# Start of the second layer: six PSUM banks for the turned rows, the first weight slots loaded and split before the overflow passes, and the sum of squares moved into the first mixer group

A Trainium2 kernel in raw Bass, reviewed for correctness before it was run.

## The reference

~~~python
import math
import jax, jax.numpy as jnp
from jax import lax
import numpy as np
D_MODEL = 2048
BATCH = 1
SEQ = 256
DEPTH = 2
CHUNK = 64
QBLOCK = 128
N_MIXERS = 2
N_SB_LAYERS = (DEPTH + 1) // 2
N_ML_LAYERS = DEPTH // 2
EPS = 1e-6
SB_HEADS = 16
SB_HEAD_DIM = D_MODEL // SB_HEADS
SB_WIDTH = SB_HEADS * SB_HEAD_DIM
ML_HEADS = 8
ML_QK_DIM = (D_MODEL // 2) // ML_HEADS
ML_V_DIM = D_MODEL // ML_HEADS
ML_QK_WIDTH = ML_HEADS * ML_QK_DIM
ML_V_WIDTH = ML_HEADS * ML_V_DIM
ML_IN_WIDTH = 2 * ML_QK_WIDTH + 2 * ML_V_WIDTH + 2 * ML_HEADS
N_GROUPS = 4
EXPERTS_PER_GROUP = 8
N_EXPERTS = N_GROUPS * EXPERTS_PER_GROUP
TOP_K = 2
EXPERT_FF = D_MODEL // 8
kernel_name = "hybrid_stickbreaking_mlstm_hmoe"
def rmsnorm(x, g):
    xf = x.astype(jnp.float32)
    y = xf * lax.rsqrt(jnp.mean(xf * xf, axis=-1, keepdims=True) + EPS)
    return (y * g.astype(jnp.float32)).astype(x.dtype)
def stick_breaking_mixer(h, w_in, w_out):
    B, S, _ = h.shape
    qkv = h @ w_in
    q, k, v = jnp.split(qkv, 3, axis=-1)
    to_heads = lambda a: a.reshape(B, S, SB_HEADS, SB_HEAD_DIM).transpose(0, 2, 1, 3).astype(jnp.float32)
    q = to_heads(q) * (SB_HEAD_DIM ** -0.5)
    k, v = to_heads(k), to_heads(v)
    outs = []
    for blk in range(S // QBLOCK):
        t0 = blk * QBLOCK
        kn = t0 + QBLOCK
        qb, kb, vb = q[:, :, t0:kn], k[:, :, :kn], v[:, :, :kn]
        z = jnp.einsum('bhqd,bhkd->bhqk', qb, kb)
        t_idx = t0 + jnp.arange(QBLOCK)[:, None]
        s_idx = jnp.arange(kn)[None, :]
        mask = s_idx < t_idx
        log_1m = jnp.where(mask, jax.nn.log_sigmoid(-z), 0.0)
        suffix = lax.cumsum(log_1m, axis=3, reverse=True) - log_1m
        A = jnp.where(mask, jnp.exp(jax.nn.log_sigmoid(z) + suffix), 0.0)
        outs.append(jnp.einsum('bhqk,bhkd->bhqd', A, vb))
    o = jnp.concatenate(outs, axis=2)
    o = o.transpose(0, 2, 1, 3).reshape(B, S, SB_WIDTH).astype(h.dtype)
    return o @ w_out
def _mlstm_chunk_step(carry, inp):
    C, n, m = carry
    qc, kc, vc, ic, fc = inp
    L = qc.shape[2]
    b = jnp.cumsum(fc, axis=-1)
    bL = b[..., -1]
    causal = jnp.tril(jnp.ones((L, L), dtype=bool))
    D = b[..., :, None] - b[..., None, :] + ic[..., None, :]
    D = jnp.where(causal, D, -1e30)
    m_inter = b + m[..., None]
    m_t = jnp.maximum(m_inter, jnp.max(D, axis=-1))
    W = jnp.einsum('bhtd,bhsd->bhts', qc, kc) * jnp.where(causal, jnp.exp(D - m_t[..., None]), 0.0)
    inter = jnp.exp(m_inter - m_t)
    num = inter[..., None] * jnp.einsum('bhtd,bhde->bhte', qc, C) + jnp.einsum('bhts,bhse->bhte', W, vc)
    den = inter * jnp.einsum('bhtd,bhd->bht', qc, n) + jnp.sum(W, axis=-1)
    h = num / jnp.maximum(jnp.abs(den), jnp.exp(-m_t))[..., None]
    key_log = bL[..., None] - b + ic
    m_new = jnp.maximum(bL + m, jnp.max(key_log, axis=-1))
    decay = jnp.exp(key_log - m_new[..., None])
    carry_scale = jnp.exp(bL + m - m_new)
    C_new = carry_scale[..., None, None] * C + jnp.einsum('bhs,bhsd,bhse->bhde', decay, kc, vc)
    n_new = carry_scale[..., None] * n + jnp.einsum('bhs,bhsd->bhd', decay, kc)
    return (C_new, n_new, m_new), h
def mlstm_mixer(h, w_in, b_i, b_f, g_head, w_out):
    B, S, _ = h.shape
    NC = S // CHUNK
    proj = (h @ w_in).astype(jnp.float32)
    q, k, v, o, i_raw, f_raw = jnp.split(
        proj, np.cumsum([ML_QK_WIDTH, ML_QK_WIDTH, ML_V_WIDTH, ML_V_WIDTH, ML_HEADS]).tolist(), axis=-1)
    i_log = i_raw + b_i.astype(jnp.float32)
    f_log = jax.nn.log_sigmoid(f_raw + b_f.astype(jnp.float32))
    def chunked(a, d):
        return a.reshape(B, NC, CHUNK, ML_HEADS, d).transpose(1, 0, 3, 2, 4)
    qc = chunked(q, ML_QK_DIM) * (ML_QK_DIM ** -0.5)
    kc = chunked(k, ML_QK_DIM)
    vc = chunked(v, ML_V_DIM)
    ic = i_log.reshape(B, NC, CHUNK, ML_HEADS).transpose(1, 0, 3, 2)
    fc = f_log.reshape(B, NC, CHUNK, ML_HEADS).transpose(1, 0, 3, 2)
    init = (jnp.zeros((B, ML_HEADS, ML_QK_DIM, ML_V_DIM), jnp.float32),
            jnp.zeros((B, ML_HEADS, ML_QK_DIM), jnp.float32),
            jnp.zeros((B, ML_HEADS), jnp.float32))
    _, hs = lax.scan(_mlstm_chunk_step, init, (qc, kc, vc, ic, fc))
    hs = hs.transpose(1, 0, 3, 2, 4).reshape(B, S, ML_HEADS, ML_V_DIM)
    hs = hs * lax.rsqrt(jnp.mean(hs * hs, axis=-1, keepdims=True) + EPS)
    hs = hs.reshape(B, S, ML_V_WIDTH) * g_head.astype(jnp.float32)
    out = (jax.nn.sigmoid(o) * hs).astype(h.dtype)
    return out @ w_out
def hierarchical_moe(h, w_group, b_group, w_expert, b_expert, w1, w3, w2):
    B, S, D = h.shape
    t = h.reshape(B * S, D)
    g_logits = (t @ w_group + b_group).astype(jnp.float32)
    p_group = jax.nn.softmax(g_logits, axis=-1)
    g_sel = jnp.argmax(g_logits, axis=-1)
    p_sel = jnp.take_along_axis(p_group, g_sel[:, None], axis=-1)
    e_logits = (t @ w_expert + b_expert).astype(jnp.float32).reshape(-1, N_GROUPS, EXPERTS_PER_GROUP)
    e_sel = jnp.take_along_axis(e_logits, g_sel[:, None, None], axis=1)[:, 0]
    top_v, top_i = lax.top_k(e_sel, TOP_K)
    w = jax.nn.softmax(top_v, axis=-1) * p_sel
    e_idx = g_sel[:, None] * EXPERTS_PER_GROUP + top_i
    gates = jnp.sum(jax.nn.one_hot(e_idx, N_EXPERTS, dtype=jnp.float32) * w[..., None], axis=1)
    hid = jax.nn.silu(jnp.einsum('td,edf->tef', t, w1)) * jnp.einsum('td,edf->tef', t, w3)
    hid = hid * gates[..., None].astype(hid.dtype)
    out = jnp.einsum('tef,efd->td', hid, w2)
    return out.reshape(B, S, D)
def setup_inputs(seed: int = 0) -> dict:
    key = jax.random.key(seed)
    ks = jax.random.split(key, 20)
    f32 = jnp.float32
    nrm = lambda k, shape, scale: jax.random.normal(k, shape, f32) * scale
    x = nrm(ks[0], (BATCH, SEQ, D_MODEL), 1.0)
    norm_mix = 1.0 + nrm(ks[1], (DEPTH, D_MODEL), 0.01)
    norm_ffn = 1.0 + nrm(ks[2], (DEPTH, D_MODEL), 0.01)
    norm_final = 1.0 + nrm(ks[3], (D_MODEL,), 0.01)
    sb_w_in = nrm(ks[4], (N_SB_LAYERS, D_MODEL, 3 * SB_WIDTH), D_MODEL ** -0.5)
    sb_w_out = nrm(ks[5], (N_SB_LAYERS, SB_WIDTH, D_MODEL), SB_WIDTH ** -0.5)
    ml_w_in = nrm(ks[6], (N_ML_LAYERS, D_MODEL, ML_IN_WIDTH), D_MODEL ** -0.5)
    ml_b_i = nrm(ks[7], (N_ML_LAYERS, ML_HEADS), 0.1)
    ml_b_f = jnp.linspace(3.0, 6.0, ML_HEADS, dtype=f32)[None, :] + nrm(ks[8], (N_ML_LAYERS, ML_HEADS), 0.1)
    ml_g_head = 1.0 + nrm(ks[9], (N_ML_LAYERS, ML_V_WIDTH), 0.01)
    ml_w_out = nrm(ks[10], (N_ML_LAYERS, ML_V_WIDTH, D_MODEL), ML_V_WIDTH ** -0.5)
    moe_w_group = nrm(ks[11], (DEPTH, D_MODEL, N_GROUPS), D_MODEL ** -0.5)
    moe_b_group = nrm(ks[12], (DEPTH, N_GROUPS), 0.01)
    moe_w_expert = nrm(ks[13], (DEPTH, D_MODEL, N_EXPERTS), D_MODEL ** -0.5)
    moe_b_expert = nrm(ks[14], (DEPTH, N_EXPERTS), 0.01)
    moe_w1 = nrm(ks[15], (DEPTH, N_EXPERTS, D_MODEL, EXPERT_FF), D_MODEL ** -0.5)
    moe_w3 = nrm(ks[16], (DEPTH, N_EXPERTS, D_MODEL, EXPERT_FF), D_MODEL ** -0.5)
    moe_w2 = nrm(ks[17], (DEPTH, N_EXPERTS, EXPERT_FF, D_MODEL), EXPERT_FF ** -0.5)
    return {"x": x, "norm_mix": norm_mix, "norm_ffn": norm_ffn, "norm_final": norm_final,
            "sb_w_in": sb_w_in, "sb_w_out": sb_w_out,
            "ml_w_in": ml_w_in, "ml_b_i": ml_b_i, "ml_b_f": ml_b_f, "ml_g_head": ml_g_head,
            "ml_w_out": ml_w_out,
            "moe_w_group": moe_w_group, "moe_b_group": moe_b_group,
            "moe_w_expert": moe_w_expert, "moe_b_expert": moe_b_expert,
            "moe_w1": moe_w1, "moe_w3": moe_w3, "moe_w2": moe_w2}
def reference(x, norm_mix, norm_ffn, norm_final, sb_w_in, sb_w_out,
              ml_w_in, ml_b_i, ml_b_f, ml_g_head, ml_w_out,
              moe_w_group, moe_b_group, moe_w_expert, moe_b_expert, moe_w1, moe_w3, moe_w2):
    for i in range(DEPTH):
        h = rmsnorm(x, norm_mix[i])
        j = i // N_MIXERS
        if i % N_MIXERS == 0:
            x = x + stick_breaking_mixer(h, sb_w_in[j], sb_w_out[j])
        else:
            x = x + mlstm_mixer(h, ml_w_in[j], ml_b_i[j], ml_b_f[j], ml_g_head[j], ml_w_out[j])
        h = rmsnorm(x, norm_ffn[i])
        x = x + hierarchical_moe(h, moe_w_group[i], moe_b_group[i], moe_w_expert[i], moe_b_expert[i],
                                 moe_w1[i], moe_w3[i], moe_w2[i])
    return rmsnorm(x, norm_final)
_drawn_inputs = setup_inputs
def setup_inputs(seed=0):
    import zlib
    import numpy as np
    out = dict(_drawn_inputs(seed))
    spreads = {}
    factors = {'norm_final': 34.599,
     'ml_b_i': 64.0,
     'ml_g_head': 13.208,
     'moe_b_group': 2.768,
     'moe_b_expert': 2.706}
    for name, (base, spread) in spreads.items():
        noise = np.random.default_rng([zlib.crc32(name.encode()), seed]).standard_normal(out[name].shape)
        drawn = base * np.exp(spread * noise) if base else spread * noise
        out[name] = __import__('jax').numpy.asarray(drawn.astype(out[name].dtype))
    for name, factor in factors.items():
        out[name] = (out[name] * factor).astype(out[name].dtype)
    return out
~~~

## The kernel before

This version passed the check below.

Parts that the change does not touch are left out, as marked.

~~~python
from contextlib import ExitStack
import numpy as np
import concourse.bass as bass
from concourse import mybir
F32 = mybir.dt.float32
F32R = mybir.dt.float32r
I32 = mybir.dt.int32
ALU = mybir.AluOpType
ACT = mybir.ActivationFunctionType
AX = mybir.AxisListType.X
P = 128
D = 2048
T = 256
TB = T // P
KT = D // P
EPS = 1e-6
SB_HEADS, SB_DH = 16, 128
ML_HEADS, ML_DQ, ML_DV = 8, 128, 256
GROUPS, PER_GROUP = 4, 8
EXPERTS = GROUPS * PER_GROUP
FF = D // 8
ROUTER = GROUPS + EXPERTS
CAP = 32
QUAD = P // CAP
NQUAD = EXPERTS // QUAD
SLOTS = 12
HILO = 3
SLOT = 2048
COLS = 512
CSLOT = 4
TRI = 384
CLAMP = 40.0
SBG = 4
MLG = 2
NGROUP = 4
GATE_M = 5 * ML_HEADS
SMALL_LOADS = 4 + 2 * (KT // 4) + 4
XC = D // COLS
BANKS = ["T0", "T1", "A0", "A1", "G0", "G1", "S0", "S1"]
ARENA = 7280
RAW = 3
MIX_SLOTS = 12 * NGROUP + 16
OUT_ORDER = [(0, 0), (0, 1), (0, 2), (1, 0), (1, 1), (1, 2), (0, 3), (1, 3),
             (2, 0), (2, 1), (2, 2), (2, 3), (3, 0), (3, 1), (3, 2), (3, 3)]
SB_STEPS = [(2, "score", 0), (6, "score", 1), (14, "suffix", 0), (18, "suffix", 1),
            (20, "score", 2), (26, "out", 0), (28, "score", 3), (30, "out", 1),
            (38, "suffix", 2), (42, "suffix", 3), (50, "out", 2), (54, "out", 3)]
FIRST_STEPS = [(1 + n, "squares", n) for n in range(8)] + [(13, "rstd", 0), (17, "row", 0)]
ROUTER_STEPS = [(66, "turn", 0), (74, "turn", 1), (82, "logits", 0), (90, "logits", 1), (104, "turn", 2),
                (114, "logits", 2), (130, "turn", 3), (131, "logits", 3)]
ML_STEPS = [(0, "score", 0), (4, "sigmoid", 0), (8, "score", 1), (12, "num", 0), (20, "gate", 0),
            (27, "num", 1), (29, "sigmoid", 1), (36, "gate", 1), (39, "join", 0), (54, "join", 1)]
GATE_STEPS = [(1, "rstd", 0), (7, "row", 0), (11, "gates", 0), (34, "columns", 0)] + [(66 + 3 * n, "spread", n) for n in range(8)]
def schedule(steps, slots, ends, scale=1.0, more=()):
    found = [(8 * (j - 2), 0, "split", j) for j in range(2, slots)]
    found += [(int(at * scale), 1 + n / 100, name, k) for n, (at, name, k) in enumerate(steps)]
    found += [(at, 0.5, "chunk", c) for c, at in enumerate(ends)]
    found += [(at, 2, name, k) for at, name, k in more]
    return [(at, name, k) for at, _, name, k in sorted(found)]
GROUP_ENDS = (32, 64, 96)
OUT_ENDS = (56, 64, 96, 128)
SCHEDULES = {}
for _layer, _steps in ((0, SB_STEPS), (1, ML_STEPS)):
    SCHEDULES[_layer, "first"] = schedule(GATE_STEPS if _layer else FIRST_STEPS, 14, GROUP_ENDS)
    SCHEDULES[_layer, "group"] = schedule(_steps, 14, GROUP_ENDS)
    SCHEDULES[_layer, "out"] = schedule(_steps, 16, OUT_ENDS, 0.75, ROUTER_STEPS)
def bank_uses():
    total = {b: 0 for b in BANKS}
    first = {}
    def phase(name, **n):
        first[name] = dict(total)
        for k, v in n.items():
            for b in BANKS:
                if b == k or b[0] == k:
                    total[b] += v
    phase("scales", S0=1)
    for layer in (0, 1):
        phase(("norm_mix", layer), T=2, A=2)
        phase(("row", layer), T1=1)
        if layer:
            phase(("gates", layer), T=1, A=ML_HEADS // 2)
        phase(("mix", layer), G=2 * NGROUP, S=NGROUP, T=(3 if layer else 2) * NGROUP, A=(1 if layer else 2) * NGROUP)
        phase(("out", layer), G=2, S=2)
        phase(("norm_ffn", layer), A=XC, T0=1)
        phase(("route", layer), G0=1)
        phase(("gather", layer), G=2)
        phase(("moe", layer), G=5 * NQUAD - 2, A=2 * NQUAD, T=2 * NQUAD, S=4 * NQUAD)
    return first
def build(nc, x_in, norm_mix, norm_ffn, norm_final, sb_w_in, sb_w_out, ml_w_in, ml_b_i, ml_b_f,
          ml_g_head, ml_w_out, moe_w_group, moe_b_group, moe_w_expert, moe_b_expert,
# ... lines 91 to 93 left out
    with ctx:
# ... lines 95 to 102 left out
        def sem(name):
            return ctx.enter_context(nc.semaphore(name))
        KB = 1024
# ... lines 106 to 207 left out
        psum = {b: ctx.enter_context(nc.psum_tensor(f"psum_{b}", [P, 512], F32)) for b in BANKS}
# ... lines 209 to 260 left out
        extra_ready = sem("extra_ready")
        disp_gated = sem("disp_gated")
        silu_exp = sem("silu_exp")
        exp_taken = sem("exp_taken")
        hid_ready = sem("hid_ready")
        over = [{n: sem(f"over_{n}_{layer}") for n in (
            "slots", "rows_filled", "rows", "spread_filled", "spread", "w_loaded", "w_used", "acc",
            "turned", "exp", "hid", "y", "scattered", "done")} for layer in (0, 1)]
        out_ready = sem("out_ready")
        out_stored = sem("out_stored")
        block = ctx.enter_context(nc.Block())
        def turned_bank(layer, u):
            bank = BANKS[u % 4]
            return bank, first_use["norm_mix", layer][bank] + u // 4
        def group_bank(c, b):
            return f"{'GSG'[c]}{b}"
        def chunk_filled(layer, i, c, b):
            bank = group_bank(c, b)
            return filled[bank], i * (1 if c == 1 else 2) + (first_use["mix", layer][bank] + c // 2 + 1)
        def out_filled(layer, c, b):
            bank = f"{'GS'[c % 2]}{b}"
            return filled[bank], first_use["out", layer][bank] + c // 2 + 1
        def value_chunk(layer):
            return 1 if layer else 2
        def value_parts(layer, i, b):
            c = value_chunk(layer)
# ... lines 287 to 295 left out
        def split_was_read(layer, i, j):
# ... lines 297 to 307 left out
            return split_read, i * 9 + (layer * (9 * NGROUP + 12) + 3 * c + j % 4 + 1)
        def split_hi(act, layer, i, j):
            n = mix_slot(layer, i, j)
            former = layer * -(-(MIX_SLOTS - j % RAW) // RAW)
            act.wait_ge(raw_loaded[j % RAW], i * (16 * 12 // RAW) + 16 * (former + j // RAW + 1))
            if not (isinstance(i, int) and i == 0 and j < HILO):
                act.wait_ge(*split_was_read(layer, i, j - HILO))
            act.copy(w_hi[:, slot_place(j), :], ring[:, slot_place(j), :]).then_inc(hi_made, 1)
        def split_lo(dve, layer, i, j):
            dve.wait_ge(hi_made, mix_slot(layer, i, j) + 1)
            dve.tensor_tensor(w_lo[:, slot_place(j), :], ring[:, slot_place(j), :], w_hi[:, slot_place(j), :].bitcast(F32),
                              ALU.subtract).then_inc(lo_made, 1)
        def overflow_passes(eng, layer, expert, after=None):
            eng.wait_ge(extra_ready, layer + 1)
            extra = eng.value_load(extra_i[0:1, 0:1], min_val=0, max_val=T // CAP - 1)
# ... lines 323 to 333 left out
            unit, where = j // CSLOT, slot_at(j, first) // CSLOT
            if where == 3:
                return 16 * (layer + 1)
            former = layer * (2 * NQUAD - (where == 2))
            if first:
                return 16 * (former + (1 if unit < 3 else 2))
            return i * 32 + 16 * (former + {1: 1, 4: 2, 2: 1, 5: 2, 0: 0, 3: 1}[unit])
        def w13_tile(q, k, first):
            n = slot_at(4 * q + 2 * (k // 8), first)
            return slot_view(n, 2)[:, :, (k % 8) * FF:(k % 8 + 1) * FF]
        @block.sync
        def _(sp_eng):
            def mix_stream(layer, i):
                w = (ml_w_in if layer else sb_w_in)[0].rearrange("(k p) n -> p k n", p=P)
                for j in range(12):
                    c, k0 = j // CSLOT, 4 * (j % CSLOT)
                    if layer and isinstance(i, int) and i == 0 and j == 0:
                        sp_eng.wait_ge(*freed_moe(0, NQUAD - 1)[4])
                    elif not (isinstance(i, int) and i == 0 and j < RAW):
                        sp_eng.wait_ge(lo_made, mix_slot(layer, i, j) + (1 - RAW))
                    if layer and c == 0:
                        part, k8 = j // 2, 8 * (j % 2)
                        dst = ring[:, slot_place(j), :].rearrange("p (k n) -> p k n", k=8)
                        src = w[:, k8:k8 + 8, bass.ds(i * FF + part * ML_HEADS * ML_DQ, FF)]
                    else:
                        dst = ring[:, slot_place(j), :].rearrange("p (k n) -> p k n", k=4)
                        src = w[:, k0:k0 + 4, bass.ds(i * COLS + c * D, COLS)]
                    sp_eng.dma_start(dst, src).then_inc(raw_loaded[j % RAW], 16)
            def out_stream(layer):
                w = (ml_w_out if layer else sb_w_out)[0].rearrange("(k p) n -> p k n", p=P)
                for j, (c, n) in enumerate(OUT_ORDER):
                    sp_eng.wait_ge(lo_made, mix_slot(layer, NGROUP, j) + (1 - RAW))
                    sp_eng.dma_start(ring[:, slot_place(j), :].rearrange("p (k n) -> p k n", k=4),
                                     w[:, 4 * n:4 * n + 4, c * COLS:(c + 1) * COLS]).then_inc(raw_loaded[j % RAW], 16)
            def freed_moe(layer, i):
                base = first_use["moe", layer]
# ... lines 370 to 395 left out
            def overflow(layer):
                o = over[layer]
                def expert(k, e):
                    for half in range(2):
                        sp_eng.wait_ge(o["w_used"], k * 3 + (half + 1))
# ... lines 401 to 405 left out
                    src = moe_w2[layer].rearrange("e (k p) n -> k p e n", p=P)
                    for ft in range(2):
                        sp_eng.dma_start(over_w[:, ft:ft + 1, :], src[ft, :, bass.ds(e, 1), :]
                                         ).then_inc(o["w_loaded"], 16)
                overflow_passes(sp_eng, layer, expert)
            for n, w in ((0, norm_mix), (2, norm_ffn), (4, ml_g_head)):
                m = w.shape[0] * KT
                sp_eng.dma_start(scale_rows[n * KT:n * KT + m, :], w.rearrange("n (k p) -> (n k) p", p=P)
                                 ).then_inc(rows_loaded, 16)
            for b in range(TB):
                sp_eng.dma_start(x[:, b, :], x_in[0, b * P:(b + 1) * P, :]).then_inc(x_loaded[b], 16)
            for layer in (0, 1):
                mix_stream(layer, 0)
                with sp_eng.Fori(1, NGROUP) as g:
                    mix_stream(layer, g)
                out_stream(layer)
                attended = (filled["T1"], first_use["mix", layer]["T1"] + (3 if layer else 2) * NGROUP)
                last = len(OUT_ORDER) - RAW
                before = {SLOTS: attended, SLOTS + 1: attended}
                before.update((n, (lo_made, mix_slot(layer, NGROUP, last + n) + 1)) for n in range(RAW))
                before.update((RAW + n + m * HILO, split_was_read(layer, NGROUP, last + n))
                              for n in range(RAW) for m in range(2))
                before.update((j, out_filled(layer, 3, 1)) for j in range(RAW + 2 * HILO, SLOTS))
                before.update((j, (filled["T0"], first_use["norm_ffn", layer]["T0"] + 1)) for j in (SLOTS + 2, SLOTS + 3))
                moe_stream(layer, 0, before)
                with sp_eng.Fori(1, NQUAD) as i:
                    moe_stream(layer, i, {CSLOT * n: signal for n, signal in enumerate(freed_moe(layer, i - 1)[3:])})
                overflow(layer)
            for n in range(2 * TB):
                b, c = n // 2, slice((n % 2) * D // 2, (n % 2 + 1) * D // 2)
                sp_eng.wait_ge(out_ready, n + 1)
                sp_eng.dma_start(out[0, b * P:(b + 1) * P, c], h[:, b, c]).then_inc(out_stored, 16)
            sp_eng.wait_ge(out_stored, 16 * 2 * TB)
        @block.gpsimd
        def _(pool):
            def load_small(layer):
                s = small_loaded[layer]
                pool.dma_start(router_w[:, :, 0:GROUPS], moe_w_group[layer].rearrange("(k p) n -> p k n", p=P)).then_inc(s, 16)
                pool.dma_start(router_w[:, :, GROUPS:ROUTER], moe_w_expert[layer].rearrange("(k p) n -> p k n", p=P)).then_inc(s, 16)
                pool.dma_start(router_b[:, 0:GROUPS], moe_b_group[layer].partition_broadcast(P)).then_inc(s, 16)
# ... lines 446 to 509 left out
            for hd in range(ML_HEADS):
                pool.wait_ge(decay_exp, hd + 1)
                keep_causal(diagonals(decay[:, hd, :]), False).then_inc(decay_masked, 1)
            pool.wait_ge(filled["A1"], first_use["moe", 1]["A1"] + 2)
            pool.dma_start(last_scale[:, :], norm_final.partition_broadcast(P)).then_inc(last_scale_loaded, 16)
        @block.tensor
        def _(pe):
# ... lines 517 to 536 left out
            def rstd_rows(layer):
# ... lines 538 to 541 left out
                for b in range(TB):
                    last = mm(psum["T1"][:, b * P:(b + 1) * P], ones[:, :], diag[:, b, :], True, True)
                last.then_inc(filled["T1"], 1)
            def router_step(layer, step, c):
                base = first_use["norm_ffn", layer]
# ... lines 547 to 553 left out
                else:
# ... lines 555 to 563 left out
                    if c == XC - 1:
                        last.then_inc(filled["T0"], 1)
            def gates_logits():
                pe.wait_ge(gate_lo_made, 1)
# ... lines 568 to 570 left out
                for k in range(KT):
# ... lines 572 to 575 left out
                    last = mm(dst, lo, xT_hi[:, k, :], False, k == KT - 1)
                last.then_inc(filled["T0"], 1)
            def gates_turn():
                base = first_use["gates", 1]
# ... lines 580 to 582 left out
                for n, row in enumerate((g_u, g_em)):
                    for b in range(TB):
                        c = (n * TB + b) * ML_HEADS
                        last = pe.transpose(psum["T1"][:, c:c + ML_HEADS], row[:, b * P:(b + 1) * P],
                                            ident[0:ML_HEADS, 0:ML_HEADS])
                last.then_inc(filled["T1"], 1)
            def gates_spread(hd):
                bank = ("A0", "A1")[hd % 2]
# ... lines 591 to 683 left out
            def ml_step(g, step, k):
# ... lines 685 to 693 left out
                if step == "num":
# ... lines 695 to 701 left out
                    mm(psum["T1"][:, 0:ML_DV + 1], w[:, P:T], v_one[:, 0, k, :], True, False)
                    mm(psum["T1"][:, 0:ML_DV + 1], w[:, T:TRI], v_one[:, 1, k, :], False, True).then_inc(filled["T1"], 1)
                if step == "join":
                    pe.wait_ge(gated_ready, g * MLG + k + 1)
# ... lines 706 to 787 left out
            def fold_turn(bank, a):
                for c in range(4):
                    last = mm(psum[bank][:, c * CAP:(c + 1) * CAP], a[:, c * P:(c + 1) * P], fold[:, :], True, True)
                last.then_inc(filled[bank], 1)
            def quad(layer, i, more):
                base = first_use["moe", layer]
                first = isinstance(i, int) and i == 0
# ... lines 795 to 827 left out
                for half in range(2):
# ... lines 829 to 840 left out
                    for dc in (2 * half, 2 * half + 1):
                        g = f"G{dc % 2}"
                        pe.wait_ge(emptied[g], i * 5 + (base[g] + y0 + half + 1))
                        for b in range(TB):
                            s = f"S{b}"
                            claim(s, i * 4 + base[s] + dc)
                            mm(psum[s][:, :], spread[:, b, :], y[:, dc * COLS:(dc + 1) * COLS], True, True).then_inc(filled[s], 1)
            def experts(layer):
                pe.wait_ge(disp_ready, 2 * layer + 1)
# ... lines 850 to 858 left out
            def overflow(layer):
                o = over[layer]
                over_x = xe[:, 0:QUAD, :].rearrange("p k n -> p (k n)").rearrange("p (k s) -> p k s", s=CAP)
                def expert(k, e):
                    pe.wait_ge(o["slots"], k + 1)
                    for kt in range(KT):
                        for b in range(TB):
# ... lines 866 to 890 left out
                    pe.wait_ge(o["y"], k + 1)
                    pe.wait_ge(o["spread"], k + 1)
                    for dc in range(4):
                        for b in range(TB):
# ... lines 895 to 900 left out
            pe.transpose(psum["S0"][:, 0:5 * KT], scale_rows[0:5 * KT, :], ident[0:5 * KT, 0:5 * KT]
                         ).then_inc(filled["S0"], 1)
            for layer in (0, 1):
                if layer:
# ... lines 905 to 914 left out
        def _(act):
            act.preload_act_table_set("natural_log_exp_and_others")
            def sum_squares(b, c):
                act.activation(squares[:, :], x[:, b, c * COLS:(c + 1) * COLS], ACT.Square,
                               accum_out=sumsq_c[:, b, c:c + 1])
                act.drain()
            def rstd_seed_of(n):
                act.drain().then_inc(squares_done, 1)
                act.wait_ge(mean_ready, n + 1)
                act.activation(rstd[:, :], mean_eps[:, :], ACT.Ln)
                act.drain()
                act.activation(rstd[:, :], rstd[:, :], ACT.Exp, scale=-0.5).then_inc(rstd_seed, 1)
            def scaled_hi(layer):
                for u in range(KT // 2):
                    bank, n = turned_bank(layer, u)
                    act.wait_ge(filled[bank], n + 1)
                    for k in (0, 1):
                        last = act.activation(xT_hi[:, 2 * u + k, :], psum[bank][:, k * T:(k + 1) * T], ACT.Copy,
                                              scale=scales[:, layer, 2 * u + k:2 * u + k + 1])
                    last.then_inc(row_hi_made, 1)
                    if u in (1, 3):
                        split_hi(act, layer, 0, u // 2)
            def take_values(layer, i):
                if isinstance(i, int) and i == 0:
                    act.wait_ge(rstd_ready, 2 * layer + 1)
                bank, full, src, dst = value_parts(layer, i, 0)
                act.wait_ge(*full)
                act.activation(dst, src, ACT.Copy, scale=rstd[:, 0:1]).then_inc(emptied[bank], 1)
            def turn_copy(layer, c):
                act.wait_ge(filled["A0"], first_use["norm_ffn", layer]["A0"] + c + 1)
                act.copy(xT[:, 4 * c:4 * c + 2, :].rearrange("p k t -> p (k t)"), psum["A0"][:, :]).then_inc(emptied["A0"], 1)
            def sb_group(kind, g, i):
                base = first_use["mix", 0]
# ... lines 948 to 970 left out
                        act.wait_ge(suffix_summed, g * SBG + k + 1)
                        act.activation(prob[:, k % 2, :], psum[a][:, 0:TRI], ACT.Exp).then_inc(emptied[a], 1)
                        act.drain().then_inc(prob_exp, 1)
                    if step == "out":
                        act.wait_ge(filled[t], g * 2 + (base[t] + k // 2 + 1))
                        act.copy(o_hi[:, bass.ds(g * SBG + k, 1), :], psum[t][:, 0:T].unsqueeze(1)).then_inc(out_hi_made, 1)
            def ml_group(kind, g, i):
                base = first_use["mix", 1]
                for _, step, k in SCHEDULES[1, kind]:
                    t = f"T{k % 2}"
                    if step == "split":
                        split_hi(act, 1, i, k)
                    if step == "rstd":
                        rstd_seed_of(2)
                    if step == "turn":
                        turn_copy(1, k)
                    if step == "chunk" and kind != "out" and k == 1:
                        take_values(1, i)
                    if step == "chunk" and kind != "out" and k == 2:
                        for b in range(TB):
                            bank = group_bank(2, b)
                            act.wait_ge(*chunk_filled(1, i, 2, b))
                            act.activation(o_exp[:, b, :], psum[bank][:, :], ACT.Exp, scale=neg_rstd[:, b:b + 1]
                                           ).then_inc(emptied[bank], 1)
                    if step == "chunk" and kind == "out":
# ... lines 996 to 1027 left out
            def gates_decay(hd):
                if hd == 0:
                    act.wait_ge(emptied["T1"], first_use["gates", 1]["T1"] + 1)
                a = f"A{hd % 2}"
                act.wait_ge(filled[a], first_use["gates", 1][a] + hd // 2 + 1)
                act.activation(decay[:, hd, 0:T], psum[a][:, 0:T], ACT.Exp, bias=u_col[:, 0, hd:hd + 1])
                act.activation(decay[:, hd, T:TRI], psum[a][:, P:T], ACT.Exp, bias=u_col[:, 1, hd:hd + 1]
                               ).then_inc(emptied[a], 1)
                act.drain().then_inc(decay_exp, 1)
            def experts(layer):
                act.wait_ge(rstd_ready, 2 * layer + 2)
                for b in range(TB):
                    act.activation(h[:, b, :], x[:, b, :], ACT.Copy, scale=rstd[:, b:b + 1]).then_inc(h_ready, 1)
                act.wait_ge(group_shift, layer + 1)
                act.activation(gexp, gexp, ACT.Exp).then_inc(group_exp, 1)
                act.wait_ge(top2_gap, layer + 1)
                act.activation(dm, dm, ACT.Exp).then_inc(top2_exp, 1)
                def quad(i, more):
# ... lines 1046 to 1049 left out
                        act.wait_ge(exp_taken, i * QUAD + (layer * EXPERTS + q + 1))
                        act.activation(ex, psum[t][:, 0:2 * CAP], ACT.Exp, scale=-1.0).then_inc(silu_exp, 1)
                    for b in range(TB):
                        g = f"G{b}"
                        act.wait_ge(filled[g], i * 5 + (base[g] + 1))
                        act.copy(spread[:, b, :], psum[g][:, 0:P]).then_inc(emptied[g], 1)
                    for q in range(QUAD):
                        silu(q)
                    for dc in range(4):
                        g = f"G{dc % 2}"
                        act.wait_ge(filled[g], i * 5 + (base[g] + (3 if more else 1) + dc // 2 + 1))
                        act.copy(y[:, dc * COLS:(dc + 1) * COLS], psum[g][:, :]).then_inc(emptied[g], 1)
                        if not more and dc % 2:
                            for c, b in ((dc - 1, 0), (dc - 1, 1), (dc, 0), (dc, 1)):
                                act.wait_ge(emptied[f"S{b}"], base[f"S{b}"] + 4 * (NQUAD - 1) + c + 1)
                                sum_squares(b, c)
                with act.Fori(0, NQUAD - 1) as i:
                    quad(i, True)
                quad(NQUAD - 1, False)
            def overflow(layer):
                o = over[layer]
                def expert(k, e):
                    act.wait_ge(o["spread_filled"], k + 1)
                    act.copy(spread[0:CAP, :, :].rearrange("p b t -> p (b t)"), psum["G1"][0:CAP, 0:T]).then_inc(o["spread"], 1)
                    act.wait_ge(o["turned"], k + 1)
                    act.activation(ex, psum["T0"][:, 0:2 * CAP], ACT.Exp, scale=-1.0).then_inc(o["exp"], 1)
                    act.wait_ge(o["w_used"], k * 3 + 4)
                    for dc in range(4):
                        act.copy(y[0:CAP, dc * COLS:(dc + 1) * COLS], psum[("A1", "T1", "S0", "S1")[dc]][0:CAP, :])
                    act.drain().then_inc(o["y"], 1)
                def after():
                    act.wait_ge(o["done"], 1)
                    for b in range(TB):
                        for c in range(XC):
                            sum_squares(b, c)
                overflow_passes(act, layer, expert, after)
            act.wait_ge(scales_made, 1)
            for layer in (0, 1):
                group = ml_group if layer else sb_group
                scaled_hi(layer)
                group("first", None, 0)
                with act.Fori(1, NGROUP) as i:
                    group("group", i - 1, i)
                group("out", NGROUP - 1, NGROUP)
                rstd_seed_of(2 * layer + 1)
                experts(layer)
                overflow(layer)
            rstd_seed_of(4)
        @block.vector
        def _(dve):
# ... lines 1100 to 1107 left out
                dve.tensor_scalar(neg_rstd[:, :], rstd[:, :], -1.0, None, ALU.mult)
                dve.drain().then_inc(rstd_ready, 1)
            def scaled_lo(layer):
                for u in range(KT // 2):
                    bank, n = turned_bank(layer, u)
                    dve.wait_ge(row_hi_made, layer * KT // 2 + u + 1)
                    for k in (0, 1):
                        last = dve.scalar_tensor_tensor(
                            out=xT_lo[:, 2 * u + k, :], in0=psum[bank][:, k * T:(k + 1) * T],
                            scalar=scales[:, layer, 2 * u + k:2 * u + k + 1], in1=xT_hi[:, 2 * u + k, :].bitcast(F32),
                            op0=ALU.mult, op1=ALU.subtract)
                    last.then_inc(emptied[bank], 1)
                    if u == 1:
                        split_lo(dve, layer, 0, 0)
                dve.wait_ge(pool_lo_made, layer + 1)
                dve.sem_inc(lo_made, 1)
            def make_diag():
                for b in range(TB):
                    dve.tensor_scalar(diag[:, b, :], ident[:, :], rstd[:, b:b + 1], None, ALU.mult)
                dve.drain().then_inc(row_ready, 1)
            def take_row(layer):
                dve.wait_ge(filled["T1"], first_use["row", layer]["T1"] + 1)
                dve.tensor_copy(rstd_row, psum["T1"][:, 0:T]).then_inc(emptied["T1"], 1)
                dve.drain()
            def times_row(dst, bank, scale):
# ... lines 1133 to 1139 left out
            def take_chunk(layer, i, c):
                if c == value_chunk(layer):
                    bank, full, src, dst = value_parts(layer, i, 1)
                    dve.wait_ge(*full)
                    dve.tensor_scalar(dst, src, rstd[:, 1:2], None, ALU.mult).then_inc(emptied[bank], 1)
                elif c < 2:
                    for n in range(TB):
# ... lines 1147 to 1154 left out
            def common_step(layer, kind, step, k, i):
# ... lines 1156 to 1169 left out
                if step == "turn":
                    dve.wait_ge(filled["A1"], first_use["norm_ffn", layer]["A1"] + k + 1)
                    dve.tensor_copy(xT[:, 4 * k + 2:4 * k + 4, :].rearrange("p k t -> p (k t)"), psum["A1"][:, :]
                                    ).then_inc(emptied["A1"], 1)
            def refine(r_, v_, t_):
                dve.tensor_tensor(t_, r_, r_, ALU.mult)
# ... lines 1176 to 1182 left out
            def sb_group(kind, g, i):
                base = first_use["mix", 0]
                for _, step, k in SCHEDULES[0, kind]:
# ... lines 1186 to 1196 left out
                    if step == "score":
                        dve.wait_ge(filled[a], g * 2 + (base[a] + k // 2 + 1))
                        dve.tensor_scalar(soft[:, k % 2, :], psum[a][:, 0:TRI], CLAMP, None, ALU.min).then_inc(clipped, 1)
                        dve.wait_ge(softplus_log, g * SBG + k + 1)
                        dve.tensor_tensor(sp[:, k % 2, :], soft[:, k % 2, :], psum[a][:, 0:TRI], ALU.max)
# ... lines 1202 to 1276 left out
            def gates_early():
                pg = psum["T0"]
                dve.wait_ge(filled["T0"], first_use["gates", 1]["T0"] + 1)
                row = rstd_row[0:ML_HEADS]
                dve.tensor_tensor(g_y, pg[0:ML_HEADS, 0:T], row, ALU.mult)
                dve.tensor_copy(g_u, pg[GATE_M - ML_HEADS:GATE_M, 0:T]).then_inc(emptied["T0"], 1)
                dve.drain()
                dve.tensor_scalar(g_y, g_y, gate_b[:, 1:2], -1.0, ALU.add, ALU.mult)
                dve.tensor_tensor(g_u, g_u, row, ALU.mult)
                dve.drain()
                dve.tensor_scalar(g_clip, g_y, CLAMP, None, ALU.min).then_inc(gate_clip, 1)
                dve.wait_ge(gate_log, 1)
                dve.tensor_tensor(g_sp, g_clip, g_y, ALU.max)
# ... lines 1290 to 1303 left out
            def gates_cols():
                dve.wait_ge(filled["T1"], first_use["gates", 1]["T1"] + 1)
                pg = psum["T1"]
                w = TB * ML_HEADS
                dve.tensor_copy(u_col.rearrange("p b h -> p (b h)"), pg[:, 0:w])
                dve.tensor_copy(m_col.rearrange("p b h -> p (b h)"), pg[:, w:2 * w]).then_inc(emptied["T1"], 1)
            def add_chunk(layer, c):
                for b in range(TB):
# ... lines 1312 to 1317 left out
            def route(layer):
                base = first_use["route", layer]
                dve.tensor_scalar(rank, iota[:, 0:PER_GROUP], -1.0, float(PER_GROUP + 1), ALU.mult, ALU.add)
                dve.wait_ge(filled["T0"], first_use["norm_ffn", layer]["T0"] + 1)
                for b in range(TB):
                    last = dve.scalar_tensor_tensor(out=logits[:, b, :], in0=psum["T0"][:, b * ROUTER:(b + 1) * ROUTER],
                                                    scalar=rstd[:, b:b + 1], in1=router_b[:, :],
                                                    op0=ALU.mult, op1=ALU.add)
                last.then_inc(emptied["T0"], 1)
                dve.drain()
                gl = logits[:, :, 0:GROUPS]
# ... lines 1329 to 1398 left out
            def experts(layer):
                base = first_use["moe", layer]
                def take_rows(c, n):
                    g = f"G{c % 2}"
                    dve.wait_ge(filled[g], n + 1)
                    dve.tensor_tensor(xe[:, 4 * c:4 * c + 4, :], psum[g][:, :].rearrange("p (k n) -> p k n", k=4),
                                      wide(expert_scale[:, layer, 4 * c:4 * c + 4].unsqueeze(2), [P, 4, P]), ALU.mult
                                      ).then_inc(emptied[g], 1)
                def quad(i, more):
                    for b in range(TB):
                        dve.tensor_tensor(disp_g[:, b, :].rearrange("p (e s) -> p e s", e=QUAD),
# ... lines 1410 to 1416 left out
                    def silu(q):
                        t = f"T{q % 2}"
                        dve.wait_ge(silu_exp, i * QUAD + (layer * EXPERTS + q + 1))
                        dve.tensor_scalar(sg, ex, 1.0, None, ALU.add).then_inc(exp_taken, 1)
                        dve.drain()
                        dve.reciprocal(sg, sg)
# ... lines 1423 to 1438 left out
                    for dc in range(4):
                        for b in range(TB):
                            s = f"S{b}"
                            dve.wait_ge(filled[s], i * 4 + (base[s] + dc + 1))
                            xs = x[:, b, dc * COLS:(dc + 1) * COLS]
                            dve.tensor_tensor(xs, xs, psum[s][:, :], ALU.add).then_inc(emptied[s], 1)
                    dve.drain()
                for c in range(4):
                    take_rows(c, first_use["gather", layer][f"G{c % 2}"] + c // 2)
                dve.tensor_scalar(count_lt[:, :], thresholds[:, :], count_max[:, 0:1], None, ALU.is_lt)
                dve.drain()
                dve.tensor_reduce(extra_f[:, :], count_lt[:, :], AX, ALU.add)
                dve.drain()
                dve.tensor_copy(extra_i[:, :], extra_f[:, :])
                dve.drain().then_inc(extra_ready, 1)
                with dve.Fori(0, NQUAD - 1) as i:
                    quad(i, True)
                quad(NQUAD - 1, False)
                dve.drain()
            def overflow(layer):
                o = over[layer]
                dve.sem_inc(o["w_used"], 1)
                def expert(k, e):
                    for b in range(TB):
                        at = posm[:, b, bass.ds(e, 1)]
                        dve.tensor_scalar(at, at, -float(CAP), None, ALU.add)
                    dve.drain()
                    for b in range(TB):
                        dve.tensor_scalar(over_d[:, b, :], iota[:, :], posm[:, b, bass.ds(e, 1)], None, ALU.is_equal)
                    dve.drain()
                    for b in range(TB):
                        dve.tensor_scalar(over_g[:, b, :], over_d[:, b, :], gates[:, b, bass.ds(e, 1)], None, ALU.mult)
                    dve.drain().then_inc(o["slots"], 1)
                    dve.wait_ge(o["rows_filled"], k + 1)
                    over_x = xe[:, 0:QUAD, :].rearrange("p k n -> p (k n)").rearrange("p (k s) -> p k s", s=CAP)
# ... lines 1474 to 1476 left out
                    dve.wait_ge(o["w_used"], k * 3 + 3)
                    dve.tensor_copy(acc[:, 0, :], psum["A0"][:, :]).then_inc(o["acc"], 1)
                    dve.wait_ge(o["exp"], k + 1)
                    dve.tensor_scalar(sg, ex, 1.0, None, ALU.add)
# ... lines 1481 to 1492 left out
                    dve.drain()
                def after():
                    dve.drain().then_inc(o["done"], 1)
                overflow_passes(dve, layer, expert, after)
            dve.wait_ge(filled["S0"], 1)
            dve.tensor_copy(scales[:, :, :].rearrange("p n k -> p (n k)"), psum["S0"][:, 0:5 * KT]).then_inc(emptied["S0"], 1)
            dve.drain().then_inc(scales_made, 1)
            dve.wait_ge(ident_made, 1)
# ... lines 1501 to 1519 left out
_INS = ["x", "norm_mix", "norm_ffn", "norm_final", "sb_w_in", "sb_w_out", "ml_w_in", "ml_b_i", "ml_b_f",
        "ml_g_head", "ml_w_out", "moe_w_group", "moe_b_group", "moe_w_expert", "moe_b_expert",
        "moe_w1", "moe_w3", "moe_w2"]
def kernel(**inputs):
# ... lines 1524 to 1527 left out
    for name in _INS:
        a = np.ascontiguousarray(inputs[name])
        arrays[f"in_{name}"] = a
        args.append(nc.dram_tensor(f"in_{name}", a.shape, mybir.dt.from_np(a.dtype), kind="ExternalInput").ap())
    args.append(nc.dram_tensor("out_x", (1, T, D), F32, kind="ExternalOutput").ap())
# ... lines 1533 to 1536 left out
~~~

## The change

The change shortens the path from layer 0's experts to layer 1's mixer. The transposes of `x` rotate over six PSUM banks instead of four, so the tensor engine waits less for evacuation. Layer 1's first three raw weight slots are fetched before layer 0's overflow passes, and slot 0 is split into its high and low parts at the end of `experts(0)`. Layer 1's sum of squares leaves the tail of the expert loop and runs under the first group's matmuls, as layer 0's already does, with the `row`, `gates` and `columns` steps shifted ten positions later.

~~~diff
--- before.py
+++ after.py
@@ -49,9 +49,9 @@
 ROUTER_STEPS = [(66, "turn", 0), (74, "turn", 1), (82, "logits", 0), (90, "logits", 1), (104, "turn", 2),
                 (114, "logits", 2), (130, "turn", 3), (131, "logits", 3)]
 ML_STEPS = [(0, "score", 0), (4, "sigmoid", 0), (8, "score", 1), (12, "num", 0), (20, "gate", 0),
             (27, "num", 1), (29, "sigmoid", 1), (36, "gate", 1), (39, "join", 0), (54, "join", 1)]
-GATE_STEPS = [(1, "rstd", 0), (7, "row", 0), (11, "gates", 0), (34, "columns", 0)] + [(66 + 3 * n, "spread", n) for n in range(8)]
+GATE_STEPS = (FIRST_STEPS + [(21, "gates", 0), (44, "columns", 0)] + [(66 + 3 * n, "spread", n) for n in range(8)])
 def schedule(steps, slots, ends, scale=1.0, more=()):
     found = [(8 * (j - 2), 0, "split", j) for j in range(2, slots)]
     found += [(int(at * scale), 1 + n / 100, name, k) for n, (at, name, k) in enumerate(steps)]
     found += [(at, 0.5, "chunk", c) for c, at in enumerate(ends)]
@@ -74,9 +74,9 @@
                 if b == k or b[0] == k:
                     total[b] += v
     phase("scales", S0=1)
     for layer in (0, 1):
-        phase(("norm_mix", layer), T=2, A=2)
+        phase(("norm_mix", layer), T=2, A=1, S=1)
         phase(("row", layer), T1=1)
         if layer:
             phase(("gates", layer), T=1, A=ML_HEADS // 2)
         phase(("mix", layer), G=2 * NGROUP, S=NGROUP, T=(3 if layer else 2) * NGROUP, A=(1 if layer else 2) * NGROUP)
@@ -269,10 +269,10 @@
         out_ready = sem("out_ready")
         out_stored = sem("out_stored")
         block = ctx.enter_context(nc.Block())
         def turned_bank(layer, u):
-            bank = BANKS[u % 4]
-            return bank, first_use["norm_mix", layer][bank] + u // 4
+            bank = ("T0", "T1", "A0", "A1", "S0", "S1")[u % 6]
+            return bank, first_use["norm_mix", layer][bank] + u // 6
         def group_bank(c, b):
             return f"{'GSG'[c]}{b}"
         def chunk_filled(layer, i, c, b):
             bank = group_bank(c, b)
@@ -342,11 +342,11 @@
             n = slot_at(4 * q + 2 * (k // 8), first)
             return slot_view(n, 2)[:, :, (k % 8) * FF:(k % 8 + 1) * FF]
         @block.sync
         def _(sp_eng):
-            def mix_stream(layer, i):
+            def mix_stream(layer, i, slots=range(12)):
                 w = (ml_w_in if layer else sb_w_in)[0].rearrange("(k p) n -> p k n", p=P)
-                for j in range(12):
+                for j in slots:
                     c, k0 = j // CSLOT, 4 * (j % CSLOT)
                     if layer and isinstance(i, int) and i == 0 and j == 0:
                         sp_eng.wait_ge(*freed_moe(0, NQUAD - 1)[4])
                     elif not (isinstance(i, int) and i == 0 and j < RAW):
@@ -414,9 +414,11 @@
                                  ).then_inc(rows_loaded, 16)
             for b in range(TB):
                 sp_eng.dma_start(x[:, b, :], x_in[0, b * P:(b + 1) * P, :]).then_inc(x_loaded[b], 16)
             for layer in (0, 1):
-                mix_stream(layer, 0)
+                if layer == 0:
+                    mix_stream(layer, 0, range(RAW))
+                mix_stream(layer, 0, range(RAW, 12))
                 with sp_eng.Fori(1, NGROUP) as g:
                     mix_stream(layer, g)
                 out_stream(layer)
                 attended = (filled["T1"], first_use["mix", layer]["T1"] + (3 if layer else 2) * NGROUP)
@@ -429,8 +431,10 @@
                 before.update((j, (filled["T0"], first_use["norm_ffn", layer]["T0"] + 1)) for j in (SLOTS + 2, SLOTS + 3))
                 moe_stream(layer, 0, before)
                 with sp_eng.Fori(1, NQUAD) as i:
                     moe_stream(layer, i, {CSLOT * n: signal for n, signal in enumerate(freed_moe(layer, i - 1)[3:])})
+                if layer == 0:
+                    mix_stream(1, 0, range(RAW))
                 overflow(layer)
             for n in range(2 * TB):
                 b, c = n // 2, slice((n % 2) * D // 2, (n % 2 + 1) * D // 2)
                 sp_eng.wait_ge(out_ready, n + 1)
@@ -931,9 +935,9 @@
                     for k in (0, 1):
                         last = act.activation(xT_hi[:, 2 * u + k, :], psum[bank][:, k * T:(k + 1) * T], ACT.Copy,
                                               scale=scales[:, layer, 2 * u + k:2 * u + k + 1])
                     last.then_inc(row_hi_made, 1)
-                    if u in (1, 3):
+                    if u == 3 or (u == 1 and layer == 0):
                         split_hi(act, layer, 0, u // 2)
             def take_values(layer, i):
                 if isinstance(i, int) and i == 0:
                     act.wait_ge(rstd_ready, 2 * layer + 1)
@@ -979,8 +983,10 @@
                 for _, step, k in SCHEDULES[1, kind]:
                     t = f"T{k % 2}"
                     if step == "split":
                         split_hi(act, 1, i, k)
+                    if step == "squares":
+                        sum_squares(k // XC, k % XC)
                     if step == "rstd":
                         rstd_seed_of(2)
                     if step == "turn":
                         turn_copy(1, k)
@@ -1058,15 +1064,17 @@
                     for dc in range(4):
                         g = f"G{dc % 2}"
                         act.wait_ge(filled[g], i * 5 + (base[g] + (3 if more else 1) + dc // 2 + 1))
                         act.copy(y[:, dc * COLS:(dc + 1) * COLS], psum[g][:, :]).then_inc(emptied[g], 1)
-                        if not more and dc % 2:
+                        if layer and not more and dc % 2:
                             for c, b in ((dc - 1, 0), (dc - 1, 1), (dc, 0), (dc, 1)):
                                 act.wait_ge(emptied[f"S{b}"], base[f"S{b}"] + 4 * (NQUAD - 1) + c + 1)
                                 sum_squares(b, c)
                 with act.Fori(0, NQUAD - 1) as i:
                     quad(i, True)
                 quad(NQUAD - 1, False)
+                if layer == 0:
+                    split_hi(act, 1, 0, 0)
             def overflow(layer):
                 o = over[layer]
                 def expert(k, e):
                     act.wait_ge(o["spread_filled"], k + 1)
@@ -1081,9 +1089,9 @@
                     act.wait_ge(o["done"], 1)
                     for b in range(TB):
                         for c in range(XC):
                             sum_squares(b, c)
-                overflow_passes(act, layer, expert, after)
+                overflow_passes(act, layer, expert, after if layer else None)
             act.wait_ge(scales_made, 1)
             for layer in (0, 1):
                 group = ml_group if layer else sb_group
                 scaled_hi(layer)
@@ -1116,9 +1124,9 @@
                             out=xT_lo[:, 2 * u + k, :], in0=psum[bank][:, k * T:(k + 1) * T],
                             scalar=scales[:, layer, 2 * u + k:2 * u + k + 1], in1=xT_hi[:, 2 * u + k, :].bitcast(F32),
                             op0=ALU.mult, op1=ALU.subtract)
                     last.then_inc(emptied[bank], 1)
-                    if u == 1:
+                    if u == 1 and layer == 0:
                         split_lo(dve, layer, 0, 0)
                 dve.wait_ge(pool_lo_made, layer + 1)
                 dve.sem_inc(lo_made, 1)
             def make_diag():
@@ -1453,8 +1461,10 @@
                 dve.drain().then_inc(extra_ready, 1)
                 with dve.Fori(0, NQUAD - 1) as i:
                     quad(i, True)
                 quad(NQUAD - 1, False)
+                if layer == 0:
+                    split_lo(dve, 1, 0, 0)
                 dve.drain()
             def overflow(layer):
                 o = over[layer]
                 dve.sem_inc(o["w_used"], 1)
~~~

## The check

The check is the build for the chip, then a run in the instruction-level simulator with its race detector on. The run must end, and the outputs must be finite and agree with the reference within bounds. The ways it can end:

A. it passes
B. a data race: two accesses to the same memory (SBUF, PSUM or DRAM) that nothing orders, a PSUM bank conflict among them
C. a semaphore race: a wait that different increments can meet, or an increment or clear that is not ordered with a wait and can change what the wait sees
D. deadlock or hang: instructions wait on each other for ever, whether the build finds the cycle, the simulator stops, or the run times out
E. NaN or inf turns up in an output or on the way
F. wrong values: finite, but they differ from the reference by more than the check allows
G. a read of memory that was never written or still holds another tile's data, or an access out of bounds
H. the build refuses the kernel: no space, an operand or instruction that the hardware rules do not allow, or a check of the builder such as low-precision accumulation
I. the chip stops the program with an error

## The review, before the run

**PSUM counts.** Eight turns over six banks give T0 and T1 two uses each, and A0, A1, S0 and S1 one each. That matches `phase(("norm_mix", layer), T=2, A=1, S=1)`.
- In layer 0, S0 already has the scales use. Turn 4 therefore gets n=1, and ACT waits for `filled["S0"]` at 2. DVE's scales copy supplies the first `emptied["S0"]`.
- Turns 6 and 7 return to T0 and T1 with n=first+1, freed by `scaled_lo` for turns 0 and 1.
- ACT reads a bank before DVE does, through `row_hi_made`, and DVE's `emptied` follows both reads.
- Later S users take their bases from `first_use`, so they shift together.

**Early raw load.** `mix_stream(1, 0, range(RAW))` still waits on `freed_moe(0, NQUAD - 1)[4]` at j=0.
- With 24 slots per quad cycling through three places, unit 4 of the last quad occupies ring slots 0 to 3. The three raw slots are covered.
- SP has already queued every unit of the last quad, so PE can reach that signal.
- j=3 waits for `lo_made` at 64+3−2=65, which is exactly the new early split.

**Early split.** `split_hi(act, 1, 0, 0)` waits for `raw_loaded[0]` at 16·(22+1)=368. Layer 0 loads residue 0 twenty-two times, so the count is right.
- Its target lies among slots last used for expert weights. ACT has just waited for `filled` of all four `dc` in the last quad, so PE has finished both halves of w2 and all w1/w3.
- DVE's `split_lo` waits for `hi_made` at 65 and inherits that order.
- Increment order is kept. `hi_made` goes 65 then 66, with slot 1 still split at u==3. `lo_made` goes 65, then 66 from `sem_inc`, then 67.

**No cycle at the tail.** ACT waits for SP, SP for PE's freeing of unit 4, and DVE for ACT. Loading raw slots before `overflow(layer)` on SP matters: otherwise ACT could wait for a load queued behind an overflow that needs ACT. j≥3 stays behind overflow, and nothing before overflow needs it.

**Overflow.** An expert averages 16 layer-0 tokens against `CAP` 32, so its body very likely never runs there. `over_w` would need to avoid slot 0's split, and its placement is not shown. Dropping ACT's `after` for layer 0 is sound, because the squares are now always taken later.

**Squares.** ACT reads `x` at steps 1 to 8, after `scaled_hi` has waited for all eight turns. PE reads all of `x` for those turns, so the DVE adds are ordered through PE. `squares_done` and `mean_ready` still pair at rstd 13. `sumsq_c` was last read before `mean_ready` for the previous norm. The new branch in `ml_group` handles "squares".

**Gate steps.** The row at 17 and gates at 21 precede chunk 0 at 32. Columns at 44 precede the first spread at 66. Each engine follows the same sorted list. Split 4 at 16 needs only slot 1 read, over positions 8 to 15, so no circular wait appears.

**Numerics.** The operations and the summation are unchanged.

**Least trusted place.** It is how PE knows `xT_lo` is ready before layer 1's slot 0, which covers k=0..7, turns 0 to 3. With four banks, claims for turns 4 to 7 implied turns 0 to 3 were evacuated. With six, only turns 0 and 1 are implied, and `lo_made` at 65 no longer follows any of `scaled_lo`. An explicit wait through `turned_bank` closes this. The wait lies in lines not shown, but a plain `dve.sem_inc(lo_made, 1)` without a drain suggests that `lo_made` never carried this ordering. By the Trainium skill's "PSUM — Partial Sum Buffer" page, an increment on a sequencer instruction is no completion signal. A hard-coded A-bank count there would hang instead.

Chances: A 73%, B 10%, C 2%, D 8%, E 1%, F 3%, G 1%, H 1%, I 1%.

Forecast: A

## The result

The version failed with a semaphore race.

~~~text
SemaphoreRace: DVE (I-7132) increments semaphore 136:lo_made from 1 to 2 and is not ordered after SP (I-104)'s wait for it >= 1, which can be met by DVE (I-7112) (incremented it to 1) and also by this update: on hardware the wait may pass after either.
~~~

## The repair

A later version passed the same check. Against the failing version:

~~~diff
--- before.py
+++ after.py
@@ -1122,19 +1122,19 @@
                     for k in (0, 1):
                         last = dve.scalar_tensor_tensor(
                             out=xT_lo[:, 2 * u + k, :], in0=psum[bank][:, k * T:(k + 1) * T],
                             scalar=scales[:, layer, 2 * u + k:2 * u + k + 1], in1=xT_hi[:, 2 * u + k, :].bitcast(F32),
                             op0=ALU.mult, op1=ALU.subtract)
                     last.then_inc(emptied[bank], 1)
                     if u == 1 and layer == 0:
                         split_lo(dve, layer, 0, 0)
                 dve.wait_ge(pool_lo_made, layer + 1)
-                dve.sem_inc(lo_made, 1)
+                dve.drain().then_inc(lo_made, 1)
             def make_diag():
                 for b in range(TB):
                     dve.tensor_scalar(diag[:, b, :], ident[:, :], rstd[:, b:b + 1], None, ALU.mult)
                 dve.drain().then_inc(row_ready, 1)
             def take_row(layer):
                 dve.wait_ge(filled["T1"], first_use["row", layer]["T1"] + 1)
                 dve.tensor_copy(rstd_row, psum["T1"][:, 0:T]).then_inc(emptied["T1"], 1)
                 dve.drain()
             def times_row(dst, bank, scale):
~~~

## Why

The message concerns layer 0, in two lines of `scaled_lo` that the change left alone for that layer. At u == 1 DVE issues `split_lo(dve, layer, 0, 0)`, whose `tensor_tensor` increments `lo_made` on completion. After u == 7 it issues `dve.sem_inc(lo_made, 1)`.

The instruction numbers fit, taking one instruction per call. After the split's `tensor_tensor`, each u from 2 to 7 emits one wait and two `scalar_tensor_tensor`, which is 18 instructions. The `pool_lo_made` wait is the 19th and `sem_inc` the 20th. From I-7112 that gives I-7132, the update the tool names.

The waiter is SP in `mix_stream(0, 0)` at j = 3: `sp_eng.wait_ge(lo_made, mix_slot(layer, i, j) + (1 - RAW))`. With slot numbers counted from 0 this is 3 + 1 − 3 = 1. It is meant to pass when slot 0's low part has been made. If `sem_inc` can land before the `tensor_tensor` completes, it can take the count from 0 to 1 itself.

`sem_inc` has no completion tie to earlier DVE work. The Trainium skill's "PSUM — Partial Sum Buffer" page says a sequencer-only instruction waits only for earlier instructions to be dispatched, not to complete. The order between the two increments therefore had to come through other engines.

With four banks it did:
- Turn 6 reused A0, which DVE frees at u == 2, after the split in DVE order.
- Turn 7 reused A1, freed at u == 3.
- PE fills turn 6 after that release, ACT then raises `row_hi_made`, and DVE waits for that value before it reaches `sem_inc`. So the split had completed.

With six banks, `u % 6` sends turns 6 and 7 to T0 and T1. Those are freed at u == 0 and u == 1, and `last.then_inc(emptied[bank], 1)` at u == 1 stands before the split. No bank release behind DVE's later `row_hi_made` waits depends on the split's completion. The `pool_lo_made` wait, whose producer is in omitted lines, evidently does not supply the order either, since the tool reports none.

The repair replaces the increment with `dve.drain().then_inc(lo_made, 1)`. The drain finishes only when the engine is idle, so the second increment follows the split's own. SP's wait at 1 can then be met only by the split. This is a real cure, because it adds the missing order on DVE. It also makes the increment follow all of `scaled_lo`. The whole kernel passed with this one line changed.

The early raw load, the early split in `experts(0)`, the moved squares and the shifted gate steps have nothing to do with the message. Layer 1's new split stands before a `dve.drain()`, so its two increments are ordered.

The evidence leaves some things open. PE's wait before each turn is in omitted lines, so the four-bank chain is inferred from the passing earlier version and the shown `emptied` increments. The change of `turned_bank` alone was not run. Going back to four banks should also restore the order, but this was not run.

## On a chip

The order is missing on a chip too: as said above, a sequencer increment can fire before earlier engine work completes, and SP could then reload a raw slot that `split_lo` still reads. Harm here looks unlikely, since twelve Vector instructions stand between the split and `sem_inc`, and the skill's "Advanced Engine Details and Errata" page gives that engine a queue of eight. Neither outcome was run on a chip.

## The review in hindsight

The review chose A and gave C 2%, although it held both halves of the cause.

It wrote "With four banks, claims for turns 4 to 7 implied turns 0 to 3 were evacuated. With six, only turns 0 and 1 are implied". It applied this only to `xT_lo` in layer 1. The split stands between u == 1 and u == 2, so the same loss removed the order between the split and the later `sem_inc` in layer 0.

It also saw "a plain `dve.sem_inc(lo_made, 1)` without a drain" and cited the right rule. It then used this as comfort that `lo_made` never carried the xT_lo ordering, without asking whether the increment was still ordered after the previous increment of the same semaphore.

The gap shows beside "Increment order is kept" and "`lo_made` goes 65, then 66 from `sem_inc`, then 67." That is right for layer 1, where a `dve.drain()` stands between the two increments, but the review counted only layer 1. Layer 0's wait for `lo_made` at 1 was not worked through. Asking which wait before `sem_inc` depends on the split's completion would have shown, from `u % 6` and the place of `split_lo`, that no bank reuse supplies one any more, which left only the `pool_lo_made` wait, whose producer is in omitted lines.

## What to carry to other kernels

When a buffer rotation is lengthened, list every order that the old reuse gave for free, including the order between two increments of one semaphore on the same engine. A sequencer-only increment after an engine instruction that increments on completion is not ordered behind it by program order alone, so put the later increment on a drain, or check for a chain of waits that depends on the first instruction's completion. Check lines that the diff does not touch in every layer that uses the changed rotation.
